# A change to a kernel

A Trainium2 kernel in raw Bass. Each change is traced through the code before it is run; then its result is given, and at the end why.

## The inputs

From the reference program:

~~~python
D_MODEL = 1024
BATCH = 1
SEQ = 512
DEPTH = 1
DEC_BATCH = 1
DEC_SEQ = 64
PAST_LEN = 128
CHUNK = 64
H_M = 4
HD_M = 128
D_M = H_M * HD_M
CONV_W = 4
H_FOX = 8
HD_FOX = 64
D_FOX = H_FOX * HD_FOX
FOX_BLOCK = 128
H_MEM = 4
HD_MEM = 128
D_MEM = H_MEM * HD_MEM
N_MEM = 256
N_BRANCH = 3
SPLIT_SIZES = (D_M, D_M, D_M, D_M, H_M, H_M, D_FOX, D_FOX, D_FOX, H_FOX, D_MEM, N_BRANCH * D_MODEL)
N_IN = 4 * D_M + 2 * H_M + 3 * D_FOX + H_FOX + D_MEM + N_BRANCH * D_MODEL
PEER_HEADS = 8
PEER_DQ = 256
N_KEYS = 128
N_EXPERTS = N_KEYS * N_KEYS
PEER_TOPK = 16
PEER_BLOCK = 256
EPS = 1e-6
kernel_name = 'hybrid_mlstm_fox_peer_stream'
~~~

The reference program's inputs, by name, type and shape:

~~~text
x_prompt: float32 [1, 512, 1024]
x_sample: float32 [1, 64, 1024]
mem_prompt: float32 [1, 256, 1024]
cache_fox_k: float32 [1, 1, 128, 8, 64]
cache_fox_v: float32 [1, 1, 128, 8, 64]
cache_fox_lf: float32 [1, 1, 128, 8]
state_mlstm_c: float32 [1, 1, 4, 128, 128]
state_mlstm_n: float32 [1, 1, 4, 128]
state_mlstm_m: float32 [1, 1, 4]
state_conv: float32 [1, 1, 3, 1024]
cache_mem_k: float32 [1, 1, 256, 4, 128]
cache_mem_v: float32 [1, 1, 256, 4, 128]
norm_mix: float32 [1, 1024]
w_in: float32 [1, 1024, 7184]
conv_w: float32 [1, 4, 1024]
conv_b: float32 [1, 1024]
b_m_i: float32 [1, 4]
b_m_f: float32 [1, 4]
norm_m_head: float32 [1, 512]
b_fox_f: float32 [1, 8]
norm_mem: float32 [1, 1024]
w_mem_kv: float32 [1, 1024, 1024]
w_up_m: float32 [1, 512, 1024]
w_up_f: float32 [1, 512, 1024]
w_up_c: float32 [1, 512, 1024]
w_out: float32 [1, 1024, 1024]
norm_ffn: float32 [1, 1024]
peer_wq: float32 [1, 1024, 2048]
peer_keys: float32 [1, 8, 2, 128, 128]
peer_u: float32 [1, 16384, 1024]
peer_v: float32 [1, 16384, 1024]
norm_final: float32 [1024]
~~~

## The kernel

This version passes the check below. Parts that the changes do not touch are left out, as marked.

~~~python
from contextlib import ExitStack
import concourse.bass as bass
from concourse import mybir
F32 = mybir.dt.float32
BF16 = mybir.dt.bfloat16
U32 = mybir.dt.uint32
ALU = mybir.AluOpType
ACT = mybir.ActivationFunctionType
AX = mybir.AxisListType
P = 128
D = 1024
KT = D // P
TP, TS = 512, 64
T = TP + TS
HALF = T // 2
NTT = 5
NMEM = 256
PAST = 128
HM, HF, HC = 4, 8, 4
FD = 64
NB = 3
EPS = 1e-6
NPH = 8
NKEY = 128
TOPK = 16
NHC = NPH * 2
NCH = 128
GRP = 4
NG = NCH // GRP
SQRT_HM = 128 ** -0.5
N_T, N_SMALL, N_MEMK, N_MEMV, N_MV, N_FV = 8, 1, 4, 4, 4, 4
U_T = 0
U_SMALL = U_T + N_T
U_MEMK = U_SMALL + N_SMALL
U_MEMV = U_MEMK + N_MEMK
U_MV = U_MEMV + N_MEMV
U_FV = U_MV + N_MV
U_FILL = U_FV + N_FV
N_JP = 4
N_PROJ, N_GATE = 16, N_JP * 2 * NB
U_MERGE = U_FILL + N_PROJ + N_GATE
U_OUT = U_MERGE + N_JP * NB
U_WQ = U_OUT + KT
U_PEER = U_WQ + NHC
U_V = U_PEER + NCH
RAW, RING = 4, 8
MQ, MK, FQ, FK, CQ, MO = 0, 4, 8, 12, 16, 20
FILL_SLOTS = [MO + k for k in range(4)] + [FQ + k for k in range(12)]
# ... lines 49 to 54 stand in the diff
GATE_SLOTS = 8
C_MIX, C_FFN, C_FIN, C_MEM, C_HEAD, C_CW, C_CB, C_ZB, C_IB = 0, 8, 16, 24, 32, 36, 68, 76, 77
N_PAR = 78
NSP = P
TD = T - NSP
NST = TOPK * NPH
NX = 16
TDX = TD - NX
XHALF = NX
N_XG = P // 2 // NX
RG = 6
NFT = 4
HP = P // 2
LH = NPH // 2
BODY = RING
J_G = 6
GT = 8
V_LAST = 4
FIN_ADDS = {4: (1,), 5: (2, 3), 6: (4, 5), 7: (6, 7)}
G_BODY = 7
TBLK = GT * G_BODY
NBLK = TD // TBLK
N_STEP = TD // GT
J_END = J_G + NBLK
PIECES = 8
N_TK = 16
DVE_FIRST = 4
NBK = 6
LOADS_X = 100
X_DOT, X_GELU, X_COMB = 4, 64, 72
FIRST_W = {5: (0,), 6: (1,), 7: (2, 3)}
DOTS_EARLY = 2
# ... lines 87 to 113 left out
def norms_before(t):
    if t < PRE_TILES:
        return 0
    if t >= N_PROJ:
        return HM
# ... lines 119 to 122 left out
def norm_index(h):
    return 2 * (PRE_TILES + 3 * (h + 1) + 1 + h) if h < HM - 1 else 2 * (N_PROJ + HM - 1)
# ... lines 125 to 149 left out
def program(nc, a, o):
    ctx = ExitStack()
    with ctx:
        BASE = (nc.sbuf_base + 63) // 64 * 64
        used = [BASE]
        def place(name, offset, shape, dt):
            return nc.alloc_sbuf_tensor_at(name, shape, dt, offset=offset)
        def sb(name, shape, dt):
            size = 2 if dt == BF16 else 4
            n = size
            for x in shape[1:]:
                n *= x
            t = place(name, used[0], shape, dt)
            used[0] += (n + 31) // 32 * 32
            return t
        def sem(name):
            return ctx.enter_context(nc.semaphore(name))
        ps = ctx.enter_context(nc.psum_tensor("ps", [P, 8, 512], F32))
        xT = sb("xT", [P, KT, T], F32)
        ACT_HI = used[0]
# ... lines 170 to 176 left out
        ident = sb("ident", [P, P], F32)
        causal_at = used[0]
        causal = sb("causal", [P, P], F32)
        identb_at = used[0]
        identb = sb("identb", [P, P], BF16)
# ... lines 182 to 184 left out
        oneb = sb("oneb", [P, 1], F32)
        warm = sb("warm", [P, 4], F32)
        rx = sb("rx", [P, 2, NTT], F32)
        tails = sb("tails", [P, 2, KT, 3], F32)
        tot = sb("tot", [P, 2, NTT], F32)
        rT = sb("rT", [P, 2, NFT + 1], F32)
        ARENA = used[0]
        proj = place("proj", ARENA, [P, 24, T], F32)
        proj_b = place("proj_b", ARENA, [P, 24, 2, T], BF16)
        mix_sq = place("mix_sq", ARENA, [P, KT, T], F32)
        mem_x = place("mem_x", ARENA + 8 * T * 4, [P, KT, NMEM], F32)
        mem_sq = place("mem_sq", ARENA + 8 * T * 4 + 8192, [P, KT, NMEM], F32)
        mem_h = place("mem_h", ARENA + 8 * T * 4 + 8192, [P, KT, NMEM], F32)
        mix_h = place("mix_h", ARENA + 8 * T * 4 + 16384, [P, KT, T], F32)
        used[0] = ARENA + 24 * T * 4
        V0 = used[0]
        mv = sb("mv", [P, NTT, 512], F32)
        fv = sb("fv", [P, NTT, 512], F32)
        qz = place("qz", V0, [P, 2, 2, T], F32)
        mg_hi = place("mg_hi", V0, [P, KT, T], BF16)
        mg_lo = place("mg_lo", V0 + KT * T * 2, [P, KT, T], BF16)
        mem_hi = place("mem_hi", V0, [P, KT, NMEM], BF16)
        mem_lo = place("mem_lo", V0 + 4096, [P, KT, NMEM], BF16)
        raw_hi = place("raw_hi", V0 + 8192, [P, KT, T], BF16)
        raw_lo = place("raw_lo", V0 + 8192 + KT * T * 2, [P, KT, T], BF16)
        mkT = sb("mkT", [P, HC, NMEM], F32)
        mvN = sb("mvN", [P, 2, 512], F32)
        kc = sb("kc", [P, HC, NMEM], F32)
        vc = sb("vc", [P, 2, 512], F32)
        kpast = sb("kpast", [P, HF // 2, PAST], F32)
        vpast = sb("vpast", [P, 512], F32)
        W0 = used[0]
# ... lines 217 to 222 stand in the diff
        c_row = sb("c_row", [4, T], F32)
        cum3 = place("cum3", used[0] - T * 4, [P, 704], BF16)
        pick3 = sb("pick3", [P, HF], BF16)
        cS = sb("cS", [P, NTT, HM], F32)
# ... lines 227 to 232 stand in the diff
        c0 = sb("c0", [P, HM, P], F32)
        n0 = sb("n0", [P, HM], F32)
        m0b = sb("m0b", [P, HM], F32)
        m0 = sb("m0", [4, 1], F32)
        xs = place("xs", W0 + 2 * T * 4, [P, KT, 3 + TS], F32)
        assert used[0] <= nc.sbuf_usable_end, used[0] - nc.sbuf_usable_end
        xg_hi = place("xg_hi", V0 + 2 * KT * T * 2, [P, KT, T], BF16)
        xg_lo = place("xg_lo", V0 + 3 * KT * T * 2, [P, KT, T], BF16)
        GSB = P * TBLK * 4
        qr = place("qr", ARENA, [P, 2, T], F32)
        used[0] = ARENA + 2 * T * 4
        S3 = sb("S3", [P, NHC // 2, NKEY], F32)
        rest = sb("rest", [P, NHC // 2, NKEY], F32)
        assert used[0] <= ARENA + KT * T * 4
        used[0] = ARENA + 2 * KT * T * 4
        top = sb("top", [P, NFT, NHC, TOPK], F32)
        topi = sb("topi", [P, NFT, NHC, TOPK], U32)
        top3 = sb("top3", [P, NHC // 2, TOPK], F32)
        topi3 = sb("topi3", [P, NHC // 2, TOPK], U32)
        keys = place("keys", used[0], [P, NHC, NKEY], F32)
        eq3 = place("eq3", used[0], [P, 2, TOPK, HP], BF16)
        eq = sb("eq", [P, 2, TOPK, P], BF16)
        LATE = ARENA + 2 * GSB
        assert used[0] <= LATE
        gsb = place("gsb", ARENA, [P, 2, P, TBLK], F32)
        used[0] = LATE
        trip = sb("trip", [P, 3, T], F32)
        best = sb("best", [P, NPH, TOPK], F32)
        bi = sb("bi", [P, NPH, TOPK], U32)
        ab = sb("ab", [P, 2, NPH, TOPK], U32)
        topf3 = place("topf3", used[0], [P, 2, TOPK, LH], BF16)
        topf = sb("topf", [P, 2, TOPK, NPH], BF16)
        abf3 = place("abf3", used[0], [P, 2, TOPK, LH], BF16)
        abf = sb("abf", [P, 2, TOPK, NPH], BF16)
        gs = sb("gs", [P, 2, NFT * NPH + LH], F32)
        iota16 = place("iota16", used[0], [P, TOPK, P], BF16)
        pair = sb("pair", [P, 4, P * NFT], BF16)
        candA = place("candA", used[0], [P, NPH, TOPK * TOPK], F32)
        candB = place("candB", used[0] + 8192, [P, NPH, TOPK * TOPK], F32)
# ... lines 272 to 275 left out
        HOT_END = used[0]
        iota2 = sb("iota2", [P, P, 2], BF16)
        rowf_at = used[0]
        rowf = sb("rowf", [P, NST], F32)
        rowi = sb("rowi", [P, NST], U32)
        dots = place("dots", causal_at, [P, NST], F32)
        acts = place("acts", identb_at, [P, NST], F32)
# ... lines 283 to 285 left out
        rows = sb("rows", [P, RG, D], F32)
        x_rep = sb("x_rep", [P, D], F32)
        accX = place("accX", used[0] - D * 4, [P, D], F32)
        xpair = place("xpair", rowf_at, [P, 2, P // 2], F32)
        xin = sb("xin", [P, 2, XHALF], F32)
        rowx = sb("rowx", [P, XHALF], U32)
        xtab = sb("xtab", [P, 3, XHALF], F32)
        sel = sb("sel", [P, NX], F32)
        assert used[0] <= nc.sbuf_usable_end, used[0] - nc.sbuf_usable_end
        used[0] = LATE
        W_hi = sb("W_hi", [P, RING, TD], BF16)
        W_lo = sb("W_lo", [P, RING, TD], BF16)
        Gb = [sb("Gb0", [P, NBK, GRP, TBLK], F32)]
        Hb = [sb("Hb0", [P, GRP, TD], F32)]
        wb = sb("wb", [P, 2, TD], F32)
        assert used[0] <= HOT_END
        fin_y = place("fin_y", ARENA, [P, KT, T], F32)
        fin_sq = place("fin_sq", ARENA + GSB, [P, KT, T], F32)
        used[0] = ACT_HI
        Gb.append(sb("Gb1", [P, NBK, GRP, TBLK], F32))
        Hb.append(sb("Hb1", [P, GRP, TD], F32))
        accS = sb("accS", [P, D], F32)
        assert used[0] <= ACT_HI + 2 * KT * T * 2
        gd = nc.dram_tensor("gd", (NBK, P, NCH, TBLK), F32, kind="Internal").ap()
        hd = nc.dram_tensor("hd", (NG, P, GRP, TD), F32, kind="Internal").ap()
        gz = nc.dram_tensor("gz", (N_GATE, P, T), F32, kind="Internal").ap()
        raw_loaded = [sem(f"raw_loaded{i}") for i in range(RAW)]
        hi_ready, lo_ready, unit_used = sem("hi_ready"), sem("lo_ready"), sem("unit_used")
        mem_in, x_in, par_in, small_in, cw_in = sem("mem_in"), [sem("x_in0"), sem("x_in1")], sem("par_in"), sem("small_in"), sem("cw_in")
        keys_in = sem("keys_in")
        consts, filled = sem("consts"), sem("filled")
        n_sq, n_add, n_ssq, n_rms, n_inv = sem("n_sq"), sem("n_add"), sem("n_ssq"), sem("n_rms"), sem("n_inv")
# ... lines 318 to 324 stand in the diff
        m_sw, m_acc, m_act, m_dve, m_ssq = sem("m_sw"), sem("m_acc"), sem("m_act"), sem("m_dve"), sem("m_ssq")
        m_kt, m_st = sem("m_kt"), sem("m_st")
        nb_sq, nb_hi, nb_dve, mo_sig = sem("nb_sq"), sem("nb_hi"), sem("nb_dve"), sem("mo_sig")
        q_apart, cum_zero, cum_split = sem("q_apart"), sem("cum_zero"), sem("cum_split")
        a_sc, a_max, a_neg, a_exp = sem("a_sc"), sem("a_max"), sem("a_neg"), sem("a_exp")
        a_rcp, a_norm, a_tr, a_pt = sem("a_rcp"), sem("a_norm"), sem("a_tr"), sem("a_pt")
        a_pv, a_oh, a_ol = sem("a_pv"), sem("a_oh"), sem("a_ol")
        g_ready, g_sig, g_prod, g_acc, g_mhi, g_mlo = (
            sem("g_ready"), sem("g_sig"), sem("g_prod"), sem("g_acc"), sem("g_mhi"), sem("g_mlo"))
        fill_half, fill_evac = sem("fill_half"), sem("fill_evac")
        gate_out = [sem("gate_out0"), sem("gate_out1")]
        gate_in = [sem(f"gate_in{i}") for i in range(GATE_SLOTS)]
        x2_ready = sem("x2_ready")
        q_evac, s_ready, tk1 = sem("q_evac"), sem("s_ready"), sem("tk1")
        tk, tk_exp, tk_turned, soft, paired = sem("tk"), sem("tk_exp"), sem("tk_turned"), sem("soft"), sem("paired")
        b_col, b_hot, b_prod, b_evac, b_written = (
            sem("b_col"), sem("b_hot"), sem("b_prod"), sem("b_evac"), [sem("b_written0"), sem("b_written1")])
        h_written = [sem("h_written0"), sem("h_written1")]
        gh_in = [sem("gh_in0"), sem("gh_in1")]
        gelu_done, w_mul, w_hi_done, w_lo_done = sem("gelu_done"), sem("w_mul"), sem("w_hi_done"), sem("w_lo_done")
        v_ready, acc_done = sem("v_ready"), sem("acc_done")
        half_kept, tok_turned, rows_known = sem("half_kept"), sem("tok_turned"), sem("rows_known")
        rows_in = [sem(f"rows_in{i}") for i in range(RG)]
        dot_done, acts_done, wsp_done = sem("dot_done"), sem("acts_done"), sem("wsp_done")
        comb_done, sp_ready = sem("comb_done"), sem("sp_ready")
        r2_spread, r2_kept, xr_ready, h_scaled, h_hi, h_lo = (
            sem("r2_spread"), sem("r2_kept"), sem("xr_ready"), sem("h_scaled"), sem("h_hi"), sem("h_lo"))
        x_hi, x_lo, r0_spread, r0_kept = sem("x_hi"), sem("x_lo"), sem("r0_spread"), sem("r0_kept")
        x_turned, x_kept, x_known, x_moved, rowx_known = (sem("x_turned"), sem("x_kept"), sem("x_known"), sem("x_moved"),
                                                          sem("rowx_known"))
        x_acts, x_sel, x_wsp = sem("x_acts"), sem("x_sel"), sem("x_wsp")
        y_out, r_spread = sem("y_out"), sem("r_spread")
# ... lines 357 to 412 left out
        def _(pool):
            pool.memset(ones[:, :], 1.0).then_inc(consts, 1)
            pool.memset(ident[:, :], 0.0).then_inc(filled, 1)
            pool.memset(identb[:, :], 0.0).then_inc(filled, 1)
# ... lines 417 to 424 left out
            for m in (ident, identb):
# ... lines 426 to 431 left out
            def low_half(n, k):
                pool.wait_ge(hi_ready, n + 1)
                pool.tensor_tensor(w_lo[:, k % RING, :], raw[:, k % RAW, :], w_hi[:, k % RING, :],
                                   ALU.subtract).then_inc(lo_ready, 1)
# ... lines 436 to 438 left out
            def scaled_low(k):
                pool.wait_ge(h_hi, k + 1)
                pool.wait_ge(h_scaled, k + 1)
                pool.tensor_tensor(act_lo[:, k, 0:TD], proj[:, 8 + k, 0:TD], act_hi[:, k, 0:TD], ALU.subtract).then_inc(h_lo, 1)
# ... lines 443 to 488 left out
        def _(act):
# ... lines 490 to 492 left out
            def load_small():
# ... lines 494 to 498 left out
                act.dma_start(m0b[:, :], a["m0"].broadcast_to((P, HM))).then_inc(small_in, 16)
# ... lines 500 to 552 left out
            act.wait_ge(tails_kept, 2)
# ... lines 554 to 556 left out
            def silu(c):
                act.wait_ge(conv_y, c + 1)
                act.activation(proj[:, c, :], wk[:, 3 + c % 2, :], ACT.Silu).then_inc(conv_done, 1)
# ... lines 560 to 595 left out
            def fill_out(x):
# ... lines 597 to 603 left out
                if g < 0:
                    dst = proj[:, FILL_SLOTS[t], cols]
# ... lines 606 to 620 left out
            act.activation(proj[:, MO:MO + HM, :], proj[:, MO:MO + HM, :], ACT.Sigmoid).then_inc(mo_sig, 1)
# ... lines 622 to 624 left out
            act.dma_start(o["m_p"], m_row[:, TP - 1:TP]).then_inc(late_out, 16)
            act.dma_start(o["m_s"], m_row[:, T - 1:T]).then_inc(late_out, 16)
# ... lines 627 to 640 left out
            for h in range(HM):
# ... lines 642 to 674 left out
            head_square(HM - 1)
            head_roots(HM - 1)
            act.wait_ge(m_dve, N_MD * HM)
            act.dma_start(o["cn_p"], proj[:, 0:HM, 0:P + 1]).then_inc(state_out, 16)
            act.dma_start(o["cn_s"], proj[:, 0:HM, 256:256 + P + 1]).then_inc(state_out, 16)
# ... lines 680 to 711 left out
            for i in range(len(items)):
# ... lines 713 to 720 left out
                if i == 4:
                    head_high(HM - 1)
# ... lines 723 to 830 left out
            act.activation(x_rep[:, :].rearrange("p (x q t) -> p x q t", x=KT, t=NX),
                           proj[:, 8:8 + KT, TDX:TD].unsqueeze(2).broadcast_to((P, KT, P // NX, NX)), ACT.Copy).then_inc(x_kept, 1)
            act.activation(hb[:, :, TDX:TD], ident[:, 0:2 * NX].rearrange("p (a b) -> p a b", a=2), ACT.Copy)
# ... lines 834 to 881 left out
        def _(dve):
# ... lines 883 to 887 left out
            def scaled(i, x, col, rs, h, hi, lo, beside=lambda k: None):
                for k in range(KT + 1):
# ... lines 890 to 893 left out
                    if k and hi is not None:
                        dve.wait_ge(n_hi, KT * i + k)
                        dve.tensor_tensor(lo[:, k - 1, :], h[:, k - 1, :], hi[:, k - 1, :], ALU.subtract).then_inc(n_lo, 1)
            def add_square(i, k, sq):
# ... lines 898 to 900 left out
                dve.tensor_tensor(sq[:, 0, :], sq[:, 0, :], sq[:, k, :], ALU.add).then_inc(n_add, 1)
            def first_low(n):
                dve.wait_ge(hi_ready, n + 1)
                dve.tensor_tensor(w_lo[:, n, :], raw[:, n, :], w_hi[:, n, :], ALU.subtract).then_inc(lo_ready, 1)
            dve.wait_ge(par_in, 16)
            for k in range(KT):
                dve.wait_ge(x_hi, k + 1)
                dve.scalar_tensor_tensor(out=raw_lo[:, k, :], in0=xT[:, k, :], scalar=par[:, C_MIX + k:C_MIX + k + 1],
                                         in1=raw_hi[:, k, :], op0=ALU.mult, op1=ALU.subtract).then_inc(x_lo, 1)
# ... lines 910 to 934 left out
            dve.tensor_copy(tails[:, 0, :, :], proj[:, 0:KT, TP - 3:TP]).then_inc(tails_kept, 1)
            dve.tensor_copy(tails[:, 1, :, :], proj[:, 0:KT, T - 3:T]).then_inc(tails_kept, 1)
# ... lines 937 to 940 left out
            def row(ins, wait=True):
                rd[0] += 1
                ins.then_inc(row_dve, 1)
# ... lines 944 to 947 left out
            for c in range(KT):
                y = wk[:, 3 + c % 2, :]
                w = [par[:, C_CW + 8 * j + c:C_CW + 8 * j + c + 1] for j in range(4)]
                if c >= 2:
                    dve.wait_ge(conv_done, c - 1)
                dve.tensor_scalar(y, proj[:, c, :], w[3], par[:, C_CB + c:C_CB + c + 1], ALU.mult,
                                  ALU.add).then_inc(conv_step, 1)
                step += 1
                for j in range(1, 4):
                    dve.wait_ge(conv_step, step)
                    dve.scalar_tensor_tensor(out=y[:, j:TP], in0=proj[:, c, 0:TP - j], scalar=w[3 - j],
                                             in1=y[:, j:TP], op0=ALU.mult, op1=ALU.add)
                    last = dve.scalar_tensor_tensor(out=y[:, TP:T], in0=xs[:, c, 3 - j:3 - j + TS], scalar=w[3 - j],
                                                    in1=y[:, TP:T], op0=ALU.mult, op1=ALU.add)
                    last.then_inc(conv_step if j < 3 else conv_y, 1)
                    step += j < 3
                if c == 0:
                    dve.wait_ge(unit_used, U_SMALL + 1)
                    row(dve.tensor_scalar(two(zrow[:, :]), ps[0:40, 0:2, 0:HALF], par[0:40, C_ZB:C_ZB + 1], None,
                                          ALU.add), False)
                    row(dve.tensor_scalar(two(c_row[:, :]), ps[64:68, 0:2, 0:HALF], par[64:68, C_IB:C_IB + 1], None,
                                          ALU.add), False)
            dve.wait_ge(row_act, 3)
            row(dve.scalar_tensor_tensor(out=lsig[:, :], in0=zrow[:, :], scalar=0.0, in1=trow[:, :],
                                         op0=ALU.min, op1=ALU.subtract))
            for lo_, hi_ in ((0, TP), (TP, T)):
                row(dve.tensor_tensor_scan(m_row[:, lo_:hi_], ones[0:4, 0:1].broadcast_to((4, hi_ - lo_)),
                                           lsig[0:4, lo_:hi_], 0.0, ALU.mult, ALU.add), hi_ == T)
            row(dve.tensor_tensor(c_row[:, :], c_row[:, :], m_row[:, :], ALU.subtract))
            dve.wait_ge(small_in, 9 * 16)
            row(dve.tensor_tensor_scan(nM[:, 0:TP], c_row[:, 0:TP], c_row[:, 0:TP], 0.0, ALU.max, ALU.max), False)
            row(dve.tensor_tensor_scan(nM[:, TP:T], c_row[:, TP:T], c_row[:, TP:T], m0[:, 0:1], ALU.max, ALU.max))
            row(dve.tensor_tensor(m_row[:, :], m_row[:, :], nM[:, :], ALU.add))
            row(dve.tensor_scalar(nM[:, :], nM[:, :], -1.0, None, ALU.mult))
            row(dve.tensor_copy(cum[32:40, TP + PAST:704], lsig[32:40, TP:T]), True)
            row(dve.tensor_tensor_scan(cum[32:40, 0:TP], ones[32:40, 0:1].broadcast_to((8, TP)), lsig[32:40, 0:TP],
                                       0.0, ALU.mult, ALU.add), False)
            row(dve.tensor_tensor_scan(wk[32:40, 2, 0:192], ones[32:40, 0:1].broadcast_to((8, 192)),
# ... lines 986 to 991 stand in the diff
            row(dve.memset(st[:, :, :], 0.0))
            dve.wait_ge(cS_ready, 2)
            def head_root(h, half):
                root_ = wk[:, 4, half * HALF:(half + 1) * HALF]
                dve.wait_ge(fill_evac, norm_index(h) + half + 1)
                dve.reciprocal(root_, root_).then_inc(nb_dve, 1)
            def head_scale(h):
                out = proj[:, MK + h, :]
                dve.wait_ge(nb_dve, N_NB * h + 2)
                dve.scalar_tensor_tensor(out=out, in0=out, scalar=par[:, C_HEAD + h:C_HEAD + h + 1],
                                         in1=wk[:, 4, :], op0=ALU.mult, op1=ALU.mult).then_inc(nb_dve, 1)
                dve.wait_ge(nb_dve, N_NB * h + 3)
                dve.wait_ge(mo_sig, 1)
                dve.tensor_tensor(out, out, proj[:, MO + h, :], ALU.mult).then_inc(nb_dve, 1)
            def head_low(h):
                dve.wait_ge(nb_hi, h + 1)
                dve.tensor_tensor(proj_b[:, MO + h, 1, :], proj[:, MK + h, :], proj_b[:, MO + h, 0, :],
                                  ALU.subtract).then_inc(nb_dve, 1)
            n_split = [0]
            def split_cum(part):
                def step(ins):
                    n_split[0] += 1
                    ins.then_inc(cum_split, 1)
                    dve.wait_ge(cum_split, n_split[0])
                work, rest = cum3[32:40, :], cum[32:40, :]
                if part == 0:
                    step(dve.memset(cum3[:, :], 0.0))
                    step(dve.tensor_tensor(pick3[:, :], identb[:, 32:40], identb[:, 64:72], ALU.add))
                    step(dve.tensor_tensor(pick3[:, :], pick3[:, :], identb[:, 96:104], ALU.add))
                step(dve.tensor_copy(work, rest))
                if part < 2:
                    step(dve.tensor_tensor(rest, rest, work, ALU.subtract))
                    row_ = (96, 64)[part]
                    step(dve.tensor_copy(cum3[row_:row_ + 8, :], work))
                else:
                    assert n_split[0] == N_SPLIT
            for h in range(HM):
                md = N_MD * h
                dve.wait_ge(m_bn, h + 1)
                def argument(j):
# ... lines 1032 to 1037 left out
                    dve.tensor_scalar(wk[0:rows, j % 2, 0:n], src, cS[0:rows, j, h:h + 1], 0.0, ALU.add,
# ... lines 1039 to 1052 left out
                dve.wait_ge(m_bc, h + 1)
# ... lines 1054 to 1081 left out
                dve.scalar_tensor_tensor(out=proj[:, MQ + h, 256:256 + P], in0=c0[:, h, :], scalar=ws[:, 5:6],
                                         in1=ps[:, 2, 256:256 + P], op0=ALU.mult, op1=ALU.add)
                dve.scalar_tensor_tensor(out=proj[:, MQ + h, 384:385], in0=n0[:, h:h + 1], scalar=ws[:, 5:6],
                                         in1=ps[:, 2, 384:385], op0=ALU.mult, op1=ALU.add).then_inc(m_dve, 1)
# ... lines 1086 to 1099 left out
            def out_low(i):
# ... lines 1101 to 1107 left out
                dve.tensor_tensor(proj_b[:, slot, 1, qi * P:qi * P + n], ps[:, 4 + x % 2, 0:n],
                                  proj_b[:, slot, 0, qi * P:qi * P + n], ALU.subtract).then_inc(a_ol, 1)
# ... lines 1110 to 1120 left out
            for i in range(len(items)):
# ... lines 1122 to 1127 left out
                if i in (1, 2):
                    head_root(HM - 1, i - 1)
                if i == 3:
                    head_scale(HM - 1)
                if i == 5:
                    head_low(HM - 1)
# ... lines 1134 to 1142 left out
            def merged_low(j):
                dve.wait_ge(g_mhi, j + 1)
                dve.tensor_tensor(mg_lo[:, j, :], proj[:, acc_slot(j), :], mg_hi[:, j, :], ALU.subtract).then_inc(g_mlo, 1)
            for r in range(N_GATE):
# ... lines 1147 to 1158 left out
                if b:
# ... lines 1160 to 1162 left out
                    dve.tensor_tensor(acc, acc, gate, ALU.add).then_inc(g_acc, 1)
# ... lines 1164 to 1167 left out
            def out_low(k):
                dve.wait_ge(n_hi, 2 * KT + k + 1)
                dve.scalar_tensor_tensor(out=xg_lo[:, k, :], in0=xT[:, k, :], scalar=par[:, C_FFN + k:C_FFN + k + 1],
                                         in1=xg_hi[:, k, :], op0=ALU.mult, op1=ALU.subtract).then_inc(n_lo, 1)
            for j in range(KT):
                dve.wait_ge(unit_used, U_OUT + j + 1)
                dve.tensor_tensor(two(xT[:, j, :]), ps[:, 2 * (j % 2):2 * (j % 2) + 2, 0:HALF], two(xT[:, j, :]),
                                  ALU.add).then_inc(x2_ready, 1)
# ... lines 1176 to 1181 left out
            dve.tensor_copy(iota16[:, :, :], iota[:, 0:TOPK].unsqueeze(2).broadcast_to((P, TOPK, P)))
# ... lines 1183 to 1186 left out
            def top16(step, src, rest_, vals, idx, count):
                hold()
                for x in range(count):
                    ins = dve.max(vals(x)[:, 0:8], src(x))
                step(ins)
                hold()
                for x in range(count):
                    dve.max_index(idx(x)[:, 0:8], vals(x)[:, 0:8], src(x))
                    ins = dve.match_replace(rest_(x), vals(x)[:, 0:8], src(x), -3e38)
                step(ins)
                hold()
                for x in range(count):
                    ins = dve.max(vals(x)[:, 8:16], rest_(x))
                step(ins)
                hold()
                for x in range(count):
                    ins = dve.max_index(idx(x)[:, 8:16], vals(x)[:, 8:16], rest_(x))
                step(ins)
            k1, k2 = [0], [0]
            def step1(ins):
                k1[0] += 1
                ins.then_inc(tk1, 1)
                dve.wait_ge(tk1, k1[0])
            def step2(ins, wait=True):
                k2[0] += 1
                ins.then_inc(tk, 1)
# ... lines 1213 to 1218 left out
            dve.tensor_copy(iota2[:, :, :], iota[:, :].unsqueeze(2).broadcast_to((P, P, 2)))
            def pairs_of(i, n, vals, idx, topf_, abf_, eq_):
# ... lines 1221 to 1223 left out
                firsts = lists[:, :, 0, :].unsqueeze(3).broadcast_to((P, n, TOPK, TOPK))
                seconds = lists[:, :, 1, :].unsqueeze(2).broadcast_to((P, n, TOPK, TOPK))
                places = abf_[:, :, :, :].rearrange("p c k h -> p c (k h)").unsqueeze(2).broadcast_to((P, 2, TOPK, size))
                ramp = iota16[:, :, 0:size].unsqueeze(1).broadcast_to((P, 2, TOPK, size))
                keys_ = topf_[:, :, :, :].rearrange("p c a h -> p (c a) h").unsqueeze(2).broadcast_to((P, 2 * TOPK, TOPK, n))
                eq_keys = eq_[:, :, :, :].rearrange("p c a (k h) -> p (c a) k h", h=n)
                step2(dve.tensor_copy(topf_[:, :, :, :], idx.rearrange("p (h c) a -> p c a h", c=2)))
                step2(dve.tensor_tensor(candA[:, 0:n, :].rearrange("p h (a b) -> p h a b", a=TOPK), firsts, seconds, ALU.add))
# ... lines 1232 to 1237 left out
                for m in (8, 4, 2):
                    step2(dve.tensor_tensor(eq_[:, :, 0:m, :], eq_[:, :, 0:m, :], eq_[:, :, m:2 * m, :], ALU.add))
                step2(dve.tensor_tensor(trip[:, 0:2, out], eq_[:, :, 0, :], eq_[:, :, 1, :], ALU.add))
                step2(dve.tensor_tensor(trip[:, 2, out].rearrange("p (k h) -> p h k", h=n), best[:, 0:n, :],
                                        best[:, 0:n, 0:1].broadcast_to((P, n, TOPK)), ALU.subtract))
                assert k2[0] == (i + 1) * N_TK
# ... lines 1244 to 1246 left out
            def dot(s):
                dve.wait_ge(rows_in[s % RG], 16 * (s // RG + 1))
                dve.tensor_tensor_reduce(out=rows[:, s % RG, :], in0=rows[:, s % RG, :], in1=tok, scale=1.0, scalar=0.0,
                                         op0=ALU.mult, op1=ALU.add, accum_out=dots[:, s:s + 1]).then_inc(dot_done, 1)
            full_tile(0)
            dve.scalar_tensor_tensor(out=rowf[:, :], in0=trip[:, 0, 0:NST], scalar=float(NKEY), in1=trip[:, 1, 0:NST],
                                     op0=ALU.mult, op1=ALU.add).then_inc(soft, 1)
# ... lines 1254 to 1271 left out
            for sums3, w3 in shares:
                ins = dve.tensor_reduce(sums3[:, 0, :, :], w3, AX.X, ALU.add)
            ins.then_inc(soft, 1)
# ... lines 1275 to 1277 left out
            for sums3, w3 in shares:
                for i in range(w3.shape[1]):
                    ins = dve.tensor_tensor(w3[:, i, :, :], w3[:, i, :, :],
                                            sums3[:, 1, i, :].unsqueeze(2).broadcast_to(w3[:, i, :, :].shape), ALU.mult)
            ins.then_inc(soft, 1)
            dve.wait_ge(soft, 4)
            dve.tensor_copy(share[:, :], trip[:, 2, 0:NST])
            dve.scalar_tensor_tensor(out=xpair[:, 0, :], in0=trip[:, 0, NFT * P:T], scalar=float(NKEY), in1=trip[:, 1, NFT * P:T],
                                     op0=ALU.mult, op1=ALU.add).then_inc(x_known, 1)
            dve.tensor_copy(xpair[:, 1, :], trip[:, 2, NFT * P:T]).then_inc(x_known, 1)
            dve.tensor_reduce(sel[:, :], ident[:, :].rearrange("p (q t) -> p t q", t=NX), AX.X, ALU.add).then_inc(x_sel, 1)
# ... lines 1289 to 1296 left out
            dve.tensor_tensor(pair[:, 3, 0:TD], ps[:, 4, 0:TD], pair[:, 2, 0:TD], ALU.subtract).then_inc(paired, 1)
            dve.wait_ge(paired, 1)
            lanes = iota2[:, :, :].unsqueeze(1).broadcast_to((P, GT // 2, P, 2))
            def one_hots(s):
                c = s % 2
                def of(row):
                    cols = pair[:, row, s * GT:(s + 1) * GT]
                    return cols.rearrange("p (g u) -> p g u", u=2).unsqueeze(2).broadcast_to((P, GT // 2, P, 2))
# ... lines 1305 to 1316 left out
            def unit_low(c):
# ... lines 1318 to 1320 left out
                dve.tensor_tensor(w_lo[:, (U_V + c) % RING, :], raw[:, (U_V + c) % RAW, :], w_hi[:, (U_V + c) % RING, :],
                                  ALU.subtract).then_inc(lo_ready, 1)
# ... lines 1323 to 1338 left out
            def combine(s):
                row = row_of(n_main(s))
                if s:
                    dve.scalar_tensor_tensor(out=accS[:, :], in0=row, scalar=wsp[:, s:s + 1], in1=accS[:, :],
                                             op0=ALU.mult, op1=ALU.add).then_inc(comb_done, 1)
# ... lines 1344 to 1346 left out
            def x_dot(s):
# ... lines 1348 to 1350 left out
                dve.tensor_tensor_reduce(out=row, in0=row, in1=x_rep[:, :], scale=1.0, scalar=0.0, op0=ALU.mult, op1=ALU.add,
                                         accum_out=xtab[:, 0, s:s + 1]).then_inc(comb_done, 1)
            def x_combine(s):
# ... lines 1354 to 1358 left out
                if s:
                    dve.scalar_tensor_tensor(out=accX[:, :], in0=row, scalar=xtab[:, 2, s:s + 1], in1=accX[:, :],
                                             op0=ALU.mult, op1=ALU.add).then_inc(comb_done, 1)
                else:
                    dve.tensor_scalar(accX[:, :], row, xtab[:, 2, 0:1], None, ALU.mult).then_inc(comb_done, 1)
            def w_low(c):
                dve.wait_ge(w_hi_done, c + 1)
                dve.tensor_tensor(W_lo[:, c % RING, :], wb[:, c % 2, :], W_hi[:, c % RING, :],
                                  ALU.subtract).then_inc(w_lo_done, 1)
# ... lines 1368 to 1390 left out
            for d in range(KT):
                dve.wait_ge(v_ready, d + 1)
                dve.tensor_tensor(xT[:, d, 0:TDX], ps[:, d, 0:TDX], xT[:, d, 0:TDX], ALU.add).then_inc(acc_done, 1)
                if d == 3:
                    dve.wait_ge(sp_ready, 1)
                    dve.tensor_tensor(xT[:, :, TDX:TD], ps[:, 2, 0:KT * NX].rearrange("p (a b) -> p a b", a=KT),
                                      xT[:, :, TDX:TD], ALU.add).then_inc(acc_done, 1)
                    for x in range(2):
                        dve.tensor_tensor(xT[:, 4 * x:4 * x + 4, TD:T], ps[:, x, :].rearrange("p (a b) -> p a b", a=4),
                                          xT[:, 4 * x:4 * x + 4, TD:T], ALU.add).then_inc(acc_done, 1)
# ... lines 1401 to 1410 left out
        def _(pe):
# ... lines 1412 to 1454 left out
            def x_rows():
                pe.wait_ge(n_inv, 1)
                pe.wait_ge(n_rms, 2)
                for t in range(4):
                    pe.matmul(row0[:, t * P:(t + 1) * P], rx[:, 1, t:t + 1].broadcast_to((P, P)), ident[:, :], start=True,
                              stop=True)
                pe.matmul(row0[:, TP:T], rx[TS:P, 1, 4:5].broadcast_to((P - TS, P)), ident[TS:P, TS:P], start=True,
# ... lines 1462 to 1491 left out
            def fill(p):
                f, part = p // 3, p % 3
                n, half = U_FILL + f // 2, f % 2
                if part == 0:
                    pe.wait_ge(lo_ready, n + 1)
                    if f >= 2:
                        pe.wait_ge(fill_evac, fill_index(f) - 1)
                    else:
                        pe.wait_ge(nat_evac, 2 + f)
                for m in range(part * PIECE, (part + 1) * PIECE):
                    k = m // 3
                    w, x = ((w_hi, act_hi), (w_hi, act_lo), (w_lo, act_hi))[m % 3]
                    last = pe.matmul(ps[:, 6 + half, 0:HALF], w[:, n % RING, k * P:(k + 1) * P],
                                     x[:, k, half * HALF:(half + 1) * HALF], start=(m == 0), stop=(m == 3 * KT - 1))
                if part == 2:
                    last.then_inc(unit_used if half else fill_half, 1)
            def turn_rows():
                pe.wait_ge(row_dve, 8)
                pe.wait_ge(nat_evac, 6)
                for t in range(NTT):
                    n = P if t < 4 else TS
                    last = pe.transpose(ps[0:n, 2, 4 * t:4 * t + 4], c_row[:, t * P:t * P + n], ident[0:4, 0:4])
                last.then_inc(c_turned, 1)
            for p in range(6 * PRE_TILES):
                if p == TURN_AT:
                    turn_rows()
                fill(p)
            def head_sums(h):
                pe.wait_ge(nb_sq, h + 1)
                for half in range(2):
                    pe.wait_ge(fill_evac, norm_index(h) + half - 1)
# ... lines 1523 to 1538 stand in the diff
                        pe.wait_ge(m_sw, q - 1)
                    if j < 4:
                        pe.matmul(ps[:, j % 2, 0:TP - P * j], kT[:, P * j:P * (j + 1)], qT[:, P * j:TP],
                                  start=True, stop=True).then_inc(m_s, 1)
                    else:
                        pe.matmul(ps[0:TS, 0, 0:TS], kT[:, TP:T], qT[:, TP:T], start=True, stop=True).then_inc(m_s, 1)
                p0 = 6 * PRE_TILES + h * H_PIECES
                scores(0)
# ... lines 1547 to 1555 stand in the diff
                for j in range(5):
                    pe.wait_ge(m_sw, 5 * h + j + 1)
                    if j < 4:
                        sw = wk[:, j % 2, 0:TP - P * j]
                        pe.matmul(ps[:, 4, P * j:TP], mv[:, j, P * h:P * (h + 1)], sw, start=(j == 0), stop=(j == 3))
                        pe.matmul(ps[:, 5, P * j:TP], ones[:, :], sw, start=(j == 0), stop=(j == 3)).then_inc(m_acc, 1)
                    else:
                        sw = wk[0:TS, 0, 0:TS]
                        pe.wait_ge(m_dve, N_MD * h + 2)
                        pe.matmul(ps[:, 3, 256:256 + TS], mv[0:TS, 4, P * h:P * (h + 1)], sw, start=True, stop=False)
                        pe.matmul(ps[:, 3, 256:256 + TS], c0[:, h, :], sm[:, 1, :], start=False, stop=True)
                        pe.matmul(ps[:, 3, 320:320 + TS], ones[0:TS, :], sw, start=True, stop=False)
                        pe.matmul(ps[:, 3, 320:320 + TS], n0[:, h:h + 1].broadcast_to((P, P)), sm[:, 1, :], start=False,
                                  stop=True).then_inc(m_acc, 1)
                    if j + 2 < 5:
                        scores(j + 2)
                    for p in ((3,), (4, 5), (6, 7, 8, 9), (10,), (11, 12))[j]:
                        fill(p0 + p)
                    if j == 1 and h:
                        head_sums(h - 1)
                for j in range(4):
                    pe.transpose(ps[:, 1, P * j:P * (j + 1)], kT[:, P * j:P * (j + 1)], ident[:, :])
                pe.transpose(ps[0:TS, 2, 0:P], kT[:, TP:T], ident[:, :]).then_inc(m_kt, 1)
                for p in range(13, 16):
                    fill(p0 + p)
                for p in range(16, H_PIECES):
                    fill(p0 + p)
                pe.wait_ge(m_dve, N_MD * h + 3)
                for col, rhs in ((0, lambda j: mv[:, j, P * h:P * (h + 1)]), (P, lambda j: ones[:, 0:1])):
                    for j in range(4):
                        pe.matmul(ps[:, 2, col:col + (P if col == 0 else 1)], wk[:, 0, P * j:P * (j + 1)], rhs(j),
                                  start=(j == 0), stop=(j == 3))
                pe.matmul(ps[:, 2, 256:256 + P], wk[0:TS, 1, 0:P], mv[0:TS, 4, P * h:P * (h + 1)], start=True, stop=True)
                pe.matmul(ps[:, 2, 384:385], wk[0:TS, 1, 0:P], ones[0:TS, 0:1], start=True, stop=True).then_inc(m_st, 1)
            def att_scores(i):
# ... lines 1591 to 1602 left out
                pick = pick3[:, h:h + 1].broadcast_to((P, n))
                c_lo = 0 if qi < 4 else TP
                pe.matmul(out, pick, cum3[:, c_lo:c_lo + cols], start=True, stop=False)
# ... lines 1606 to 1610 left out
                pe.matmul(out[:, cols - n:cols], identb[0:n, 0:n], maskneg[0:n, 0:n], start=False,
                          stop=True).then_inc(a_sc, 1)
            def att_values(i):
# ... lines 1614 to 1619 left out
                for b, (s0, ns) in enumerate(blocks):
                    last = pe.transpose(ps[0:ns, 2 + i % 2, b * P:b * P + n], wk[0:n, i % 2, s0:s0 + ns], ident[0:n, 0:n])
# ... lines 1622 to 1643 left out
            head_sums(HM - 1)
            for p in range(LEAD):
                fill(6 * N_PROJ + p)
            pe.wait_ge(m_dve, N_MD * HM)
            pe.wait_ge(m_act, N_MA * HM)
# ... lines 1649 to 1662 left out
            pe.wait_ge(fill_evac, 2 * (N_PROJ + N_GATE + HM))
            pe.wait_ge(nb_dve, N_NB * HM)
# ... lines 1665 to 1703 left out
            def token_rows():
                pe.wait_ge(n_inv, 3)
                for t in range(1, NFT):
                    pe.matmul(ps[:, 6, (t - 1) * P:t * P], rT[:, 1, t:t + 1].broadcast_to((P, P)), ident[:, :], start=True, stop=True)
                pe.matmul(ps[:, 6, TD - HP:TD], rT[0:HP, 1, NFT:NFT + 1].broadcast_to((HP, P)), ident[0:HP, 0:HP], start=True, stop=True)
                pe.matmul(ps[:, 6, TD:TP], rT[:, 1, 0:1].broadcast_to((P, P)), ident[:, 0:TP - TD], start=True, stop=True)
                pe.matmul(ps[:, 7, 0:TS], rT[:, 1, 0:1].broadcast_to((P, P)), ident[:, TP - TD:P], start=True,
# ... lines 1711 to 1758 left out
            for x in range(KT):
                last = pe.transpose(ps[:, 6 + x // 4, x % 4 * P:(x % 4 + 1) * P], proj[:, 8 + x, TD:T], ident[:, :])
            last.then_inc(tok_turned, 1)
            pe.wait_ge(x_kept, 1)
            for x in range(KT):
                last = pe.transpose(ps[:, 2 + x // 4, x % 4 * P:(x % 4 + 1) * P], x_rep[:, x * P:(x + 1) * P], ident[:, :])
# ... lines 1765 to 1770 left out
            for c in range(3):
                for t in range(NFT - 1):
                    pe.transpose(ps[:, 2 + c, t * P:(t + 1) * P], trip[:, c, (t + 1) * P:(t + 2) * P], ident[:, :])
                for x in range(2):
                    at = slice(x * HP, (x + 1) * HP)
                    last = pe.matmul(ps[at, 2 + c, TD - HP:TD], trip[at, c, NFT * P:T], ident[at, at], start=True, stop=True)
# ... lines 1777 to 1786 left out
            def peer_v(c, k, first=False):
# ... lines 1788 to 1790 left out
                for d in range(KT):
                    for w, x in ((w_hi, W_hi), (w_hi, W_lo), (w_lo, W_hi)):
                        ins = pe.matmul(ps[:, d, 0:TDX], w[:, slot, d * P:(d + 1) * P], x[:, k, 0:TDX],
                                        start=(first and w is w_hi and x is W_hi), stop=False)
                ins.then_inc(unit_used, 1)
# ... lines 1796 to 1804 left out
            for d in range(KT):
                for k in range(RING - V_LAST, RING):
                    slot = (U_V + k) % RING
                    for w, x in ((w_hi, W_hi), (w_hi, W_lo), (w_lo, W_hi)):
                        ins = pe.matmul(ps[:, d, 0:TDX], w[:, slot, d * P:(d + 1) * P], x[:, k, 0:TDX], start=False,
                                        stop=(k == RING - 1 and w is w_lo))
                ins.then_inc(v_ready, 1)
                if d == 3:
# ... lines 1813 to 1817 left out
                    for e in range(KT):
                        ins = pe.transpose(ps[:, e // 4, e % 4 * P:(e % 4 + 1) * P], accS[:, e * P:(e + 1) * P], ident[:, :])
                    ins.then_inc(sp_ready, 1)
# ... lines 1821 to 1829 left out
            for t in range(4):
                pe.matmul(row_[:, t * P:(t + 1) * P], tot[:, 1, t:t + 1].broadcast_to((P, P)), ident[:, :], start=True, stop=True)
            pe.matmul(row_[:, TP:T], tot[TS:P, 1, 4:5].broadcast_to((P - TS, P)), ident[TS:P, TS:P], start=True,
                      stop=True).then_inc(r_spread, 1)
_OUTS = {
    "y": (P, KT, T), "fk": (P, 4, T), "fv_p": (P, 4, 512), "fv_s": (TS, 512), "lf_p": (8, TP), "lf_s": (8, TS),
    "cn_p": (P, HM, P + 1), "m_p": (HM, 1), "conv_p": (P, KT, 3), "memk": (P, HC, NMEM),
    "memv": (P, 2, 512), "cn_s": (P, HM, P + 1), "m_s": (HM, 1), "conv_s": (P, KT, 3),
}
def kernel(**x):
# ... lines 1840 to 1844 left out
    assert x["x_prompt"].shape == (1, TP, D) and x["x_sample"].shape == (1, TS, D)
# ... lines 1846 to 1853 left out
    bounds = np.cumsum([0, 512, 512, 512, 512, HM, HM, 512, 512, 512, HF, 512, NB * D])
    mq, mk, mv, mo, mi, mf, fq, fk, fv, ff, cq, gates = [w_in[:, s:e] for s, e in zip(bounds[:-1], bounds[1:])]
    small = np.zeros((D, P), f32)
    small[:, 0:HM], small[:, 32:32 + HF], small[:, 64:64 + HM] = mf, ff, mi
# ... lines 1858 to 1869 left out
    assert units.shape == (U_PEER, P, 1024)
# ... lines 1871 to 1873 left out
    par[:, C_HEAD:C_HEAD + HM] = channels(x["norm_m_head"][0])
    par[:, C_CW:C_CW + 32] = x["conv_w"][0].reshape(4, KT, P).transpose(2, 0, 1).reshape(P, 32)
    par[:, C_CB:C_CB + KT] = channels(x["conv_b"][0])
    par[0:HM, C_ZB], par[32:32 + HF, C_ZB], par[64:64 + HM, C_IB] = x["b_m_f"][0], x["b_fox_f"][0], x["b_m_i"][0]
    ins = {
# ... lines 1879 to 1896 left out
    ins = {k: np.ascontiguousarray(v) for k, v in ins.items()}
    nc = bacc.Bacc("TRN2", target_bir_lowering=False, num_devices=1)
    a = {k: nc.dram_tensor(f"in_{k}", v.shape, mybir.dt.from_np(v.dtype), kind="ExternalInput").ap()
         for k, v in ins.items()}
    o = {k: nc.dram_tensor(f"out_{k}", s, F32, kind="ExternalOutput").ap() for k, s in _OUTS.items()}
    program(nc, a, o)
    r = run(nc, [{f"in_{k}": v for k, v in ins.items()}], core_ids=[0]).results[0]
# ... lines 1904 to 1908 left out
    out = (
        y[:TP].reshape(1, TP, D), y[TP:].reshape(1, TS, D),
        fk[:TP].reshape(1, 1, TP, *heads), r["fv_p"].transpose(1, 0, 2).reshape(1, 1, TP, *heads),
        r["lf_p"].T.reshape(1, 1, TP, HF), r["cn_p"][:, :, :P].transpose(1, 0, 2).reshape(1, 1, HM, P, P),
        r["cn_p"][:, :, P].T.reshape(1, 1, HM, P), r["m_p"].reshape(1, 1, HM),
# ... lines 1914 to 1917 left out
        r["lf_s"].T.reshape(1, 1, TS, HF), r["cn_s"][:, :, :P].transpose(1, 0, 2).reshape(1, 1, HM, P, P),
        r["cn_s"][:, :, P].T.reshape(1, 1, HM, P), r["m_s"].reshape(1, 1, HM),
# ... lines 1920 to 1922 left out
~~~

## The check

Each version is built for the chip and then run in the instruction-level simulator with its race detector on. The run must end, and the outputs must be finite and agree with the reference within bounds. A version can fail by a data race, a semaphore race, a deadlock, NaN or inf, wrong values, a read of memory that it has not written, or a refusal by the build. The simulator fills memory that was never written with NaN and refuses most reads of bytes that still belong to an earlier tile.

## Change 1, to the kernel above

~~~diff
--- before.py
+++ after.py
@@ -49,6 +49,7 @@
 PRE_TILES = 4
 FV_BANKS = {2: 0, 3: 1, 0: 4, 1: 5}
 TURN_AT = 18
+N_PARTS = 9
 PIECE = 8
 H_PIECES = (N_PROJ - PRE_TILES) * 6 // HM
 LEAD = 6
@@ -217,6 +218,7 @@
         wk = sb("wk", [P, 5, T], F32)
         R0 = used[0]
         lsig = sb("lsig", [40, T], F32)
+        mn = place("mn", used[0], [4, 2, T], F32)
         m_row = sb("m_row", [4, T], F32)
         nM = sb("nM", [4, T], F32)
         cum = sb("cum", [P, 704], F32)
@@ -227,6 +229,10 @@
         stage = place("stage", R0, [P, 2, T], F32)
         zrow = place("zrow", W0, [40, T], F32)
         trow = place("trow", W0 + 2304, [40, T], F32)
+        mn_rest = place("mn_rest", W0 + 2 * T * 4, [4, 2, T], F32)
+        mn_work = place("mn_work", W0 + 4 * T * 4, [4, 2, T], BF16)
+        mn3 = place("mn3", ARENA + FILL_SLOTS[-1] * T * 4, [P, 2, T], BF16)
+        pick_m = sb("pick_m", [P, HM], BF16)
         st = sb("st", [P, 2, 4], F32)
         sm = sb("sm", [P, 2, TS], F32)
         ws = sb("ws", [P, 8], F32)
@@ -318,7 +324,7 @@
         n_scaled, n_hi, n_lo = sem("n_scaled"), sem("n_hi"), sem("n_lo")
         t_evac, nat_evac, memk_evac = sem("t_evac"), sem("nat_evac"), sem("memk_evac")
         row_dve, row_act, c_turned, cS_ready = sem("row_dve"), sem("row_act"), sem("c_turned"), sem("cS_ready")
-        tails_kept = sem("tails_kept")
+        tails_kept, mn_split = sem("tails_kept"), sem("mn_split")
         xs_ready, conv_step, conv_y, conv_done = sem("xs_ready"), sem("conv_step"), sem("conv_y"), sem("conv_done")
         early_out, late_out, conv_out, state_out = sem("early_out"), sem("late_out"), sem("conv_out"), sem("state_out")
         m_bn, m_bc, m_s, m_arg, m_exp, m_mask = sem("m_bn"), sem("m_bc"), sem("m_s"), sem("m_arg"), sem("m_exp"), sem("m_mask")
@@ -986,6 +992,21 @@
                                        cum[32:40, TP:704], 0.0, ALU.mult, ALU.add))
             row(dve.tensor_scalar(cum[32:40, 0:TP], cum[32:40, 0:TP], -(FD ** 0.5), None, ALU.mult), False)
             row(dve.tensor_scalar(cum[32:40, TP:704], wk[32:40, 2, 0:192], -(FD ** 0.5), None, ALU.mult))
+            parts = [0]
+            def part(ins):
+                parts[0] += 1
+                ins.then_inc(mn_split, 1)
+                dve.wait_ge(mn_split, parts[0])
+            part(dve.memset(mn3[:, :, :], 0.0))
+            part(dve.tensor_tensor(pick_m[:, :], identb[:, 0:HM], identb[:, 32:32 + HM], ALU.add))
+            part(dve.tensor_tensor(pick_m[:, :], pick_m[:, :], identb[:, 64:64 + HM], ALU.add))
+            part(dve.tensor_copy(mn3[0:4, :, :], mn[:, :, :]))
+            part(dve.tensor_tensor(mn_rest[:, :, :], mn[:, :, :], mn3[0:4, :, :], ALU.subtract))
+            part(dve.tensor_copy(mn_work[:, :, :], mn_rest[:, :, :]))
+            part(dve.tensor_copy(mn3[32:36, :, :], mn_work[:, :, :]))
+            part(dve.tensor_tensor(mn_rest[:, :, :], mn_rest[:, :, :], mn_work[:, :, :], ALU.subtract))
+            part(dve.tensor_copy(mn3[64:68, :, :], mn_rest[:, :, :]))
+            assert parts[0] == N_PARTS
             dve.wait_ge(c_turned, 1)
             dve.tensor_copy(cS[:, 0:4, :], ps[:, 2, 0:16].rearrange("p (a b) -> p a b", a=4)).then_inc(cS_ready, 1)
             dve.tensor_copy(cS[0:TS, 4, :], ps[0:TS, 2, 16:20]).then_inc(cS_ready, 1)
@@ -1523,16 +1544,17 @@
                     pe.matmul(ps[:, 6 + half, 0:HALF], ones[:, :], wk[:, 4, half * HALF:(half + 1) * HALF],
                               start=True, stop=True).then_inc(m_ssq, 1)
             pe.wait_ge(nat_evac, 11)
+            pe.wait_ge(mn_split, N_PARTS)
             pe.wait_ge(row_dve, 16)
             pe.wait_ge(cS_ready, 2)
             pe.wait_ge(conv_done, KT)
             pe.wait_ge(small_in, 9 * 16)
             for h in range(HM):
-                pick = ident[0:4, h:h + 1].broadcast_to((4, P))
+                pick = pick_m[0:68, h:h + 1].broadcast_to((68, P))
                 qT, kT = proj[:, MQ + h, :], proj[:, MK + h, :]
                 if h:
                     pe.wait_ge(m_dve, N_MD * (h - 1) + 7)
-                pe.matmul(ps[:, 2, :], pick, nM[:, 0:TP], start=True, stop=True).then_inc(m_bn, 1)
+                pe.matmul(ps[:, 2, :], pick, mn3[0:68, 1, 0:TP], start=True, stop=True).then_inc(m_bn, 1)
                 def scores(j):
                     q = 5 * h + j
                     if j >= 2:
@@ -1547,9 +1569,9 @@
                 scores(1)
                 if h:
                     pe.wait_ge(m_dve, N_MD * h)
-                pe.matmul(ps[:, 3, 0:TS], pick, nM[:, TP:T], start=True, stop=True)
-                pe.matmul(ps[:, 4, :], pick, m_row[:, 0:TP], start=True, stop=True)
-                pe.matmul(ps[:, 3, TS:2 * TS], pick, m_row[:, TP:T], start=True, stop=True).then_inc(m_bc, 1)
+                pe.matmul(ps[:, 3, 0:TS], pick, mn3[0:68, 1, TP:T], start=True, stop=True)
+                pe.matmul(ps[:, 4, :], pick, mn3[0:68, 0, 0:TP], start=True, stop=True)
+                pe.matmul(ps[:, 3, TS:2 * TS], pick, mn3[0:68, 0, TP:T], start=True, stop=True).then_inc(m_bc, 1)
                 for p in range(3):
                     fill(p0 + p)
                 pe.wait_ge(m_act, N_MA * h + 3)
~~~

### Trace

1. Hunks in order.
 - `N_PARTS = 9`: a semaphore target.
 - `mn` is placed over the coming `m_row` and `nM`, shape [4, 2, T] F32.
 - `mn_rest` is at W0+4608, `mn_work` at W0+9216 and `mn3` at `FILL_SLOTS[-1]` of the arena. `pick_m` is a new `sb` of [P, 4] BF16.
 - Semaphore `mn_split` is new.
 - DVE gains nine `part` steps between the last cumulative `row` and `dve.wait_ge(c_turned, 1)`.
 - PE gains `pe.wait_ge(mn_split, N_PARTS)`. The four spread matmuls per head (banks 2, 3, 4) change from F32 K=4 to BF16 K=68.

2. Does `mn` really cover the two rows? T = 576, so a row is 2304 bytes, which is 72 × 32 and takes no padding. `mn = place("mn", used[0], ...)` stands just before `m_row = sb(...)` and `nM = sb(...)`. Hence `mn[:,0,:]` is `m_row` and `mn[:,1,:]` is `nM`. The matmuls use index 1 where `nM` stood and index 0 where `m_row` stood, with the same column ranges.

3. Are both rows final and fully written on partitions 0 to 3? `m_row` gets 0:TP and TP:T from the two scans, then `+ nM`. `nM` gets 0:TP and TP:T, then `* -1.0`. The last line before the parts, `row(dve.tensor_scalar(cum[32:40, TP:704], ...))`, uses the default wait, so `row_dve` has counted every earlier row operation. No NaN bytes and no same-engine stale read arise here.

4. Arithmetic of the split. Step 4 of the parts writes the BF16 rounding of `mn` to partitions 0:4. Step 5 forms the remainder. Step 6 rounds it into `mn_work`, and step 7 copies that to 32:36. Step 8 subtracts it, and step 9 rounds the rest into 64:68. Three 8-bit significands cover an fp32 value.
 `pick_m` sums identb columns 0:4, 32:36 and 64:68, so column h is one at partitions h, 32+h and 64+h. For h = 0 that is 0, 32, 64; for h = 3 it is 3, 35, 67, inside `0:68`. The other rows among 0:68 are zero in `mn3` by the memset, so no NaN is multiplied by zero. The sum in fp32 PSUM restores the value.

5. Operand legality. Both matmul operands are BF16 and start at partition 0 with 68 partitions. The largest output is 512 columns, one bank. `ps[:, 3, 0:TS]` and `TS:2*TS` keep their separate start and stop flags, and neither accumulates afterwards. On DVE, the two-input operations are identb with identb or with `pick_m` (start 0), and `mn` or `mn_rest` with `mn3[0:4]` or `mn_work` (start 0). The Trainium skill's page "VectorE: DVE Perf Modes" warns about two SBUF inputs starting in different quadrants. Here only single-input copies have an output at 32 or 64, so that pair never forms.

6. Same-engine ordering. That page also says the DRAIN does not make a read-after-write safe. Each `part` increments `mn_split` and waits for its own count, 1 through 9, before the next. The assert holds with nine calls. PE waits for 9, which only all nine increments can meet.

7. Who owned the `mn3` bytes before? `FILL_SLOTS` has 4 + 12 entries, and the last is FQ+11 = 19. Slot 19 covers arena bytes 43776 to 46080, and `mn3` is 2·576·2 = 2304 bytes, exactly that slot. `mix_h` starts at 18432+16384 = 34816, so its chunks 3 and 4 once lay there. Those belong to the input norm. DVE has since waited for `unit_used` at U_SMALL+1, and that unit is itself made from that norm's activations. The four early tiles go to slots 20 to 23, and the tails and convolution use 0 to 7.

8. Who owns them afterwards? Tile 15 is the one whose evacuation writes slot 19. Its pieces are 90 to 95. Head 0 issues pieces 24 to 41, head 1 42 to 59 and head 3 78 to 95. For head 3, p0 = 78, so piece 90 is p0+12, issued after `m_bn` and after the three `mn3` matmuls ending in `m_bc`. The ACT evacuation needs `fill_half` or `unit_used` from pieces 92 and 95. PE matmuls start and complete in program order by "TensorE: Matmul & The Clock Gate". The last read of `mn3` is therefore done before the overwrite.

9. `mn_rest` covers wk slots 2 and 3 on partitions 0:4, and `mn_work` covers slot 4. `xs` in slot 2 was read only by earlier DVE operations. The cumulative temporary `wk[32:40, 2, 0:192]` is on other partitions. `zrow` and `trow` are slots 0 and 1. Later users of slots 2 to 4 come with the heads, behind `m_bn`, which PE issues after its `mn_split` wait.

10. The remaining owner of slots 3 and 4 is the convolution. `y = wk[:, 3 + c % 2, :]` is read by ACT in `silu(c)`. DVE waits `conv_done` only to c-1, so at c = 2 it waits for 1 and at c = 7 for 6. Can silu 6 (slot 3) or silu 7 (slot 4) still be reading when parts 5 and 6 write? The only later DVE wait on ACT is `dve.wait_ge(row_act, 3)`. If ACT issues its three row activations after `silu(7)`, its strict FIFO closes the matter. If they stand among the silus, nothing printed does. Those ACT lines (560 to 595) are left out. Silu and the exponential and logarithm work differ in function, so grouping by table set favours all silus first, but that is not a proof.

11. identb on DVE: Pool builds it at the start. DVE reaches the parts after `unit_used` waits on PE, whose `x_rows` already used `ident`. Whether that wait's count includes `identb` is in left-out lines. The build is at the very start of Pool's stream.

12. Waits for deadlock: the parts wait on nothing but `mn_split`. PE reaches its new wait after `turn_rows`, and DVE needs only `c_turned` afterwards. No cycle forms.

13. Space: `pick_m` adds 32 bytes. The total cannot be formed because lines 170 to 184 are partly left out. Arena and V0 offsets do not move, and `cum3` still takes `used[0] - T * 4`, the place of `c_row`.

14. Weighing. Values, legality, counts and the life of slot 19 close on printed lines. The riskiest new access is the write of `mn_rest` and `mn_work` over the wk slots of the last two silus. It is closed by `dve.wait_ge(row_act, 3)` if the row activations follow the silus, which is the likelier layout. The forecast is a pass, with a data race on wk slots 3 and 4 as the main alternative and the 32 bytes of space a distant one.

Verdict before the run: it passes the check (chance of passing: 77 in 100).

### Result

The version read memory that it had not written, or went out of bounds.

~~~text
RuntimeError: Attempt to read data for sbuf tensor mn_93 (id: 50) accessed memory that's potentially conflicting with
  - m_row_94 (line 157, 
~~~

## Trying a fix

The message refuses a read through `mn_93` (id 50) of bytes held by `m_row_94`. It is cut after "line 157,", which counts to the `return nc.alloc_sbuf_tensor_at(...)` in `place`, where `m_row` is allocated. The change allocates `mn` at `used[0]`, then `m_row` and `nM` as separate tensors on those bytes. The scans, the `nM` add and the -1.0 multiply write through the later names, and nothing writes through `mn`. Its first read, in `part(dve.tensor_copy(mn3[0:4, :, :], mn[:, :, :]))`, is therefore refused, although the addresses agree. A repair needs one owner for writer and reader. Making both rows views of one `mn` mends `m_row`, `nM` and the later subtract together. `mn_rest`, `mn_work` and `mn3` are each written and read under their own names.

~~~diff
--- before.py
+++ after.py
@@ -219,7 +219,6 @@
         R0 = used[0]
         lsig = sb("lsig", [40, T], F32)
-        mn = place("mn", used[0], [4, 2, T], F32)
-        m_row = sb("m_row", [4, T], F32)
-        nM = sb("nM", [4, T], F32)
+        mn = sb("mn", [4, 2, T], F32)
+        m_row, nM = mn[:, 0, :], mn[:, 1, :]
         cum = sb("cum", [P, 704], F32)
         c_row = sb("c_row", [4, T], F32)
~~~

All row writes and the split now use tensor `mn`, so the ownership conflict disappears. The allocation is still 4608 bytes, and every later offset stays. Printed uses slice `m_row` and `nM` as `y` is sliced from `wk`, so views should serve. A left-out use needing a tensor handle is a small risk. The larger one is a hidden race of `mn_rest` or `mn_work` with the last silus, whose order relative to the row activations is not printed. A pass is likelier. Chance of passing: 80 in 100.

The patched version failed with a data race.

~~~text
RaceCondition: Single-core race (core 0)
WRITE(mn_rest_102) without proper synchronization with prior op READ(wk_91) which is Activation instruction #114, but this WRITE is only synchronized with Activation instructions through #112.
Prior Instruction I-2243 : ACT Activation wait:S[conv_y]>=7 out=[dt.float32@proj_69_set+3456:[[13824, 128], [1, 576]]] in=[dt.float32@wk_91_set+1728:[[2880, 128], [1, 576]], 0, 1, 0] func=ActivationFunctionType.Silu  update:S[conv_done]++1
Current Instruction I-5160 : DVE TensorTensor wait:S[mn_split]>=4 out=[dt.float32@mn_rest_102_set:[[1152, 4], [1, 1152]]] in=[dt.float32@mn_93_set:[[1152, 4], [1, 1152]], dt.bfloat16@mn3_104_set:[[1152, 4], [1, 1152]]] op=AluOpType.subtract  update:S[mn_split]++1
~~~

### A second try, on top of the first

The first fault is gone: instruction I-5160, part 5, waits for `mn_split` 4, so part 4, which reads `mn_93`, ran and was not refused. The race was hidden behind it, and trace step 10 had named it as open. ACT instruction #114, I-2243, is `silu(6)`: it waits for `conv_y` 7 and reads `wk_91` at element 1728, which is 3 × 576, slot 3. I-5160, part 5, writes `mn_rest_102`, which spans slots 2 and 3 on partitions 0 to 3. DVE last waits `conv_done` for c-1 = 6 at c = 7, so only silus 0 to 5 are counted; its wait on `row_act` evidently does not cover #114, since synchronization ends at #112. Part 6 likewise writes `mn_work` over slot 4, which `silu(7)` reads. A repair that keeps these slots has to order `silu(6)` before part 5 and `silu(7)` before part 6. One wait for `conv_done` at KT covers both writes, and placed there it delays neither the memset nor the picks.

~~~diff
--- before.py
+++ after.py
@@ -1001,4 +1001,5 @@
             part(dve.tensor_tensor(pick_m[:, :], pick_m[:, :], identb[:, 64:64 + HM], ALU.add))
             part(dve.tensor_copy(mn3[0:4, :, :], mn[:, :, :]))
+            dve.wait_ge(conv_done, KT)
             part(dve.tensor_tensor(mn_rest[:, :, :], mn[:, :, :], mn3[0:4, :, :], ALU.subtract))
             part(dve.tensor_copy(mn_work[:, :, :], mn_rest[:, :, :]))
~~~

Each silu increments `conv_done` once at completion, so KT = 8 means that slots 3 and 4 are free. DVE has already issued every convolution step, and PE waits for the same count. A deadlock would need a left-out ACT wait before `silu(7)` on something DVE signals after part 5, such as `cS_ready`, which is unlikely. The memset of slot 19 came before the reported race without a complaint. Later reuse of slot 19 and of wk remains a smaller risk. Chance of passing: 86 in 100.

The patched version passed the check.

The check confirms both hunks together; the patched version was not run on a chip. The two views only quiet the name check, since bytes and instructions stay the same. The wait cures the race. It holds part 5 for `silu(7)` too, although only part 6 writes slot 4. That no left-out ACT wait would deadlock was a guess, and the run bears it out.

## Why change 1 failed

Two rules decide. The first is the check's own: most reads under one tensor name are refused when the bytes belong to another, whatever the addresses. Before the change the spread matmuls read `nM` and `m_row` under the names that DVE had written. A chip would not be harmed by this fault, by the code: the bytes are fully written, and the last `row(...)` waits on `row_dve` before the parts begin. Not run on a chip.

The second is that a write over bytes which another engine reads needs synchronization that covers that read, here a wait. Before the change, the printed reuse of these two `wk` slots after the convolution, that of slot 4, came with the heads, behind PE's `pe.wait_ge(conv_done, KT)` and `m_bn`. The new parts run on DVE ahead of that wait. This hazard does not rest on names. The ACT lines that settle the order are left out, but the message gives it: DVE was synchronized with ACT only through #112, and `silu(6)` is #114. That `silu(7)`, which waits for a later `conv_y`, was not covered either is inferred from that.

The trace in hindsight. Steps 2 and 3 are right about the bytes, but neither asks under which name they were written. Step 14 went wrong where it said that "legality" closes on printed lines, because equal bytes were taken for a legal read. The printed code held the answer: three separate allocations, no instruction with `mn` as output, and two that read it.

Step 10 asked the right question about silu 6 and silu 7, and the second run answered it: the race was real. Step 14 had called that access closed by `dve.wait_ge(row_act, 3)` on a "likelier layout", which is no closing line. The printed waits closed only silus 0 to 5, and a race there should have weighed more than a forecast of 77 in 100 gave it. The recounts of slot 19 (43776 to 46080) and of head 3's pieces (78 to 95) hold.

To carry over. When a change places a new tensor over existing ones in order to read their contents, look for a write under the new name before its first read; matching addresses do not satisfy this checker, while views of one tensor do. When it writes over a buffer that another engine reads, find the printed wait that counts the last read, and do not close the question on a likely layout.
